# A change to a kernel

A Trainium2 kernel in raw Bass. Each change is traced through the code before it is run; then its result is given, and at the end why.

## The inputs

From the reference program:

~~~python
D_MODEL = 1024
BATCH = 1
SEQ = 256
DEPTH = 1
DEC_BATCH = 8
DEC_SEQ = 8
PAST_LEN = 2048
PAGE_SIZE = 128
RET_HEADS = 4
RET_DK = 128
RET_DV = 256
RET_QK = RET_HEADS * RET_DK
RET_V = RET_HEADS * RET_DV
ROPE_BASE = 10000.0
SSM_INNER = 2 * D_MODEL
SSM_HEADDIM = 64
SSM_HEADS = SSM_INNER // SSM_HEADDIM
SSM_GROUPS = 4
SSM_DSTATE = 128
CONV_WIDTH = 4
CONV_DIM = SSM_INNER + 2 * SSM_GROUPS * SSM_DSTATE
DT_MIN = 0.001
DT_MAX = 0.1
CHUNK = 128
N_EXPERTS = 32
TOP_K = 4
D_FF = D_MODEL
SWIGLU_LIMIT = 7.0
SWIGLU_ALPHA = 1.702
MOE_BLOCK = 128
EPS = 1e-6
IN_PROJ_DIM = 2 * RET_QK + 2 * RET_V + SSM_INNER + CONV_DIM + SSM_HEADS + 2 * D_MODEL
kernel_name = 'retnet_mamba2_gptoss_hybrid_step'
~~~

The reference program's inputs, by name, type and shape:

~~~text
x_prompt: float32 [1, 256, 1024]
x_sample: float32 [8, 8, 1024]
state_ret: float32 [1, 8, 4, 128, 256]
state_ssm: float32 [1, 8, 32, 64, 128]
state_conv: float32 [1, 8, 3, 3072]
norm_mix: float32 [1, 1024]
w_in: float32 [1, 1024, 10272]
ret_norm: float32 [1, 4, 256]
w_out_ret: float32 [1, 1024, 1024]
conv_w: float32 [1, 4, 3072]
conv_b: float32 [1, 3072]
dt_bias: float32 [1, 32]
a_log: float32 [1, 32]
d_skip: float32 [1, 32]
ssm_norm: float32 [1, 2048]
w_out_ssm: float32 [1, 2048, 1024]
w_out: float32 [1, 1024, 1024]
norm_ffn: float32 [1, 1024]
w_router: float32 [1, 1024, 32]
b_router: float32 [1, 32]
w_gate_up: float32 [1, 32, 1024, 2048]
b_gate_up: float32 [1, 32, 2048]
w_down: float32 [1, 32, 1024, 1024]
b_down: float32 [1, 32, 1024]
norm_final: float32 [1024]
~~~

## The kernel

This version passes the check below. Parts that the changes do not touch are left out, as marked.

~~~python
from contextlib import ExitStack, contextmanager
import math
import numpy as np
import concourse.bass as bass
from concourse import mybir
F32 = mybir.dt.float32
BF16 = mybir.dt.bfloat16
I32 = mybir.dt.int32
U32 = mybir.dt.uint32
ALU = mybir.AluOpType
ACT = mybir.ActivationFunctionType
AX = mybir.AxisListType
P = 128
D_MODEL = 1024
SEQ, DEC_BATCH, DEC_SEQ, PAST_LEN = 256, 8, 8, 2048
TOKENS = SEQ + DEC_BATCH * DEC_SEQ
TILES = 3
ROWS = (128, 128, 64)
# ... lines 19 to 21 left out
RET_HEADS, RET_DK, RET_DV = 4, 128, 256
# ... lines 23 to 28 left out
N_EXPERTS, TOP_K, D_FF = 32, 4, 1024
LIMIT, ALPHA = 7.0, 1.702
EPS = 1e-6
KT = D_MODEL // P
CH = 512
COL_Q, COL_V, COL_G, COL_Z = 0, 1024, 2048, 3072
COL_XBC = COL_Z + INNER
COL_DT = COL_XBC + CONV_DIM
# ... lines 37 to 44 stand in the diff
CHUNKS = 6
NOWHERE = float(1 << 20)
NEG = -1.0e30
# ... lines 48 to 50 left out
def constants():
# ... lines 52 to 57 left out
    scale = RET_DK ** -0.5
    def rows(a):
# ... lines 60 to 68 left out
    parts = {
# ... lines 70 to 83 left out
        "seq_cols": np.tile((np.arange(DEC_BATCH)[:, None] == np.arange(NS)[None] // DEC_SEQ).reshape(1, -1), (P, 1)),
        "cos": np.concatenate(list(np.cos(ang)), 1),
        "sin": np.concatenate(list(np.sin(ang)), 1),
        "k_decay": np.exp(lg[None] * (P - 1.0 - np.arange(P)[:, None])) * scale,
# ... lines 88 to 93 stand in the diff
                                np.where(np.arange(P)[None] // NS == np.arange(P)[:, None] // NS,
                                         SEQ + np.arange(P)[None] % NS, -1)], 1),
        "lanes": np.tile(np.arange(P)[None] % LANES, (P, 1)),
# ... lines 97 to 103 left out
    return np.ascontiguousarray(np.concatenate([np.asarray(a, f) for a in parts.values()], 1)), at, n
RET_GAMMA = [1.0 - 2.0 ** (-5.0 - h) for h in range(RET_HEADS)]
class Chain:
    def __init__(self, eng, sem):
        self.eng, self.sem, self.n, self.at = eng, sem, 0, 0
    def link(self, ins):
        ins.then_inc(self.sem, 1)
        self.n += 1
        self.eng.wait_ge(self.sem, self.at + self.n)
# ... lines 113 to 124 left out
def program(nc, x_all, cst, parc, rowp, norm_final, w_in, w_out_ret, w_out_ssm, w_out, w_router,
# ... lines 126 to 128 left out
    with ExitStack() as ctx:
        def sb(name, shape, dt=F32):
            return ctx.enter_context(nc.sbuf_tensor(name, shape, dt))
        def sem(name):
            return ctx.enter_context(nc.semaphore(name))
        CST = sb("CST", [P, CW])
        X = sb("X", [P, TILES, D_MODEL])
# ... lines 136 to 142 left out
        def const(name, width, r=P, start=0):
            return CST[0:r, C[name] + start:C[name] + start + width]
# ... lines 145 to 204 left out
        RMS = small(32)
# ... lines 206 to 221 left out
        squares, variance, deviation = sem("squares"), sem("variance"), sem("deviation")
# ... lines 223 to 263 left out
        def sync_mixer(sp):
            sp.dma_start(X[:, 0:2, :], x_all[0:SEQ, :].rearrange("(t p) d -> p t d", p=P)).then_inc(s_x, 16)
            sp.dma_start(X[0:NS, 2, :], x_all[SAMPLE, :]).then_inc(s_x, 16)
            sp.dma_start(CST[:, :], cst).then_inc(s_cst, 16)
            sp.dma_start(PARC[:, 0:736], parc).then_inc(s_par, 16)
            sp.dma_start(ROWP[:, :, :].rearrange("p a b -> p (a b)"), rowp.to_broadcast([P, 128])).then_inc(s_par, 16)
            sp.dma_start(WDT[:, :, :], w_cols(w_in, COL_DT, SSM_HEADS)).then_inc(s_wdt, 16)
            sp.dma_start(WR[:, :, :], w_cols(w_router, 0, N_EXPERTS)).then_inc(s_wdt, 16)
# ... lines 272 to 349 left out
        def tensor_mixer(pe):
# ... lines 351 to 499 left out
            def retain(t, banks, carried, open_end):
                r = ROWS[t]
                pe.wait_ge(score_ready, t + 1)
                for h in range(RET_HEADS):
                    out = banks[h // 2][0:r, RET_DV * (h % 2):RET_DV * (h % 2 + 1)]
                    v = QKV[0:r, t, 1024 + RET_DV * h:1024 + RET_DV * (h + 1)]
                    if open_end:
                        mm = pe.matmul(out, SM[0:r, h, 0:r], v, start=(h % 2 == 0), stop=False,
                                       skip_group_check=True)
# ... lines 509 to 536 left out
            for g in range(GROUPS):
                pe.matmul(PS[2 + g][0:NS, :], ZERO[:, 0:NS], ZERO[:, :], start=True, stop=False,
                          skip_group_check=True)
# ... lines 540 to 564 left out
            for n in range(6):
                mm = pe.matmul(PS[n][0:NS, :], ZERO[:, 0:NS], ZERO[:, :], start=False, stop=True,
                               skip_group_check=True)
# ... lines 568 to 622 left out
        def scalar_mixer(act, chain):
            summed = 0
            def square_sum(src, r, col, sink):
# ... lines 626 to 629 left out
                act.activation(sink, src, ACT.Square, accum_out=RMS[0:r, col:col + 1]).then_inc(squares, 1)
            act.sem_inc(raw_ready, 8)
            act.sem_inc(gate_evac, 8)
# ... lines 633 to 638 left out
            act.activation(RMS[:, 0:3], RMS[:, 0:3], ACT.Sqrt).then_inc(deviation, 1)
            with act.Fori(0, 3) as j:
                for s in range(2):
                    for m in range(4):
# ... lines 643 to 647 left out
                        act.activation(
                            raw[:, PROMPT_RAW + 1:RAW].rearrange("p (b i) -> p b i", b=DEC_BATCH)[:, :, TAPS - 1:],
                            PS[4 * s + m][:, SAMPLE].rearrange("p (b i) -> p b i", b=DEC_BATCH),
                            ACT.Copy).then_inc(raw_ready, 1)
                act.wait_ge(conv_done, j * 8 + 16)
                v = XBC[:, bass.ds(j * 8, 8), :]
                act.activation(v, v, ACT.Silu).then_inc(silu_xbc, 1)
            act.wait_ge(s_par, 32)
            act.activation(NA, a_log, ACT.Exp).then_inc(na_ready, 1)
            for place, (kind, i) in enumerate(BESIDE_QKV):
                if kind in ("x", "b", "qk"):
# ... lines 659 to 669 left out
                    act.activation(dst, src, ACT.Copy).then_inc(turn_evac, 1)
# ... lines 671 to 713 left out
            act.activation(RMS[:, 4:16], RMS[:, 4:16], ACT.Sqrt).then_inc(deviation, 1)
# ... lines 715 to 722 left out
            for t in range(TILES):
                r = ROWS[t]
                act.wait_ge(s_z_in, 16 * TILES)
                act.activation(Z[0:r, t, :], Z[0:r, t, :], ACT.Silu).then_inc(z_silu, 1)
# ... lines 727 to 732 left out
            act.activation(RMS[:, 16:28], RMS[:, 16:28], ACT.Sqrt).then_inc(deviation, 1)
            with act.Fori(0, 2) as j:
                for s in range(2):
                    for m in range(4):
                        act.wait_ge(gate_mm, j * 8 + (4 * s + m + 1))
                        act.activation(SG[:, bass.ds(j * 8 + (4 * s + m), 1), :].squeeze(1),
                                       PS[4 * s + m][:, 0:TOKENS], ACT.Sigmoid).then_inc(gate_evac, 1)
        def rms_of(dve, chain, lo, hi, width, nth, n_squares):
            v = RMS[:, lo:hi]
            dve.wait_ge(squares, n_squares)
            dve.tensor_scalar(v, v, 1.0 / width, EPS, ALU.mult, ALU.add).then_inc(variance, 1)
            dve.wait_ge(deviation, nth)
            chain.link(dve.reciprocal(v, v))
        def vector_mixer(dve, chain):
            dve.sem_inc(conv_done, 8)
            dve.sem_inc(upd_evac, 2)
            dve.sem_inc(sil_used, 2)
            dve.sem_inc(ob_evac, 4)
            dve.memset(RMS, 1.0).then_inc(rms_init, 1)
# ... lines 752 to 794 left out
            dve.tensor_scalar(CUM, ECUM, 1.0, None, ALU.add).then_inc(dt_w, 1)
# ... lines 796 to 806 left out
            def rotate(t):
# ... lines 808 to 817 left out
                dve.tensor_tensor(hi, parts[2], parts[3], ALU.add).then_inc(rotated, 1)
# ... lines 819 to 856 left out
            def weigh(u):
# ... lines 858 to 862 left out
                dve.tensor_tensor(v, v, cb.unsqueeze(1).to_broadcast([r, HPG, r]), ALU.mult).then_inc(wts_ready, 1)
            def spread(ap):
                return heads(ap, HPG, HEADDIM)
            def by_head(ap):
                return ap.rearrange("p (h n) -> p h n", h=HPG)
            def take(u):
# ... lines 869 to 872 left out
                if t == 2:
                    dve.tensor_tensor(XS[0:r, t, cols], XS[0:r, t, cols], PS[5][0:r, :], ALU.add).then_inc(y_evac, 1)
                    return
                chain.link(dve.tensor_tensor(XS[0:r, t, cols], XS[0:r, t, cols], PS[5][0:r, :], ALU.add))
                if t == 1:
# ... lines 878 to 882 left out
                    dve.tensor_tensor(SSM_PR[:, cols], SSM_PR[:, cols], PS[7][:, :], ALU.add).then_inc(y_evac, 1)
# ... lines 884 to 983 left out
            for n in range(8):
                dve.wait_ge(oa_mm, n + 1)
                dve.tensor_tensor(SG[:, n, :], SG[:, n, :], PS[n][:, 0:TOKENS], ALU.mult).then_inc(oa_evac, 1)
            dve.wait_ge(oa_evac, 8)
            with chain.fori(2, 4) as j:
                for s in range(2):
                    for m in range(2):
# ... lines 991 to 995 left out
                        dve.tensor_tensor(MERGED[:, bass.ds(j * 4 + i, 1), :].squeeze(1), a, b,
                                          ALU.add).then_inc(ob_evac, 1)
# ... lines 998 to 1005 left out
        def pool_mixer(pool, chain):
            pool.sem_inc(tails_done, 8)
# ... lines 1008 to 1073 left out
        CMP = region(32768, MAX_OVER * N_EXPERTS).rearrange("p (b e) -> p b e", e=N_EXPERTS)
        ROWS_OF = X[:, :, :].rearrange("p t n -> p (t n)")
        XG, ACTB, GLU, LIN = (ROWS_OF[:, 512 * n:512 * (n + 1)] for n in range(4))
        XTE, ACTT = (ROWS_OF[:, 512 * n:512 * (n + 1)].rearrange("p (q h n) -> p q h n", q=4, h=2) for n in (4, 5))
        YB, SILU = region(32768, 512), region(33280, 512)
        SPREAD = [region(33792 + 384 * s, 384) for s in range(2)]
# ... lines 1080 to 1083 left out
        def temp(n):
            nonlocal o
            o += n
            assert o <= 3072
            return TEMPS[:, o - n:o]
# ... lines 1089 to 1093 left out
        IDX8F = tiles(temp(24), 8)
# ... lines 1095 to 1099 left out
        MOVED = tiles(temp(96), 32)
        COUNT = temp(32)
        OVER_OF = temp(32)
        OVER_TO = temp(32)
        FIRST_OVER = temp(32)
        PICKED = temp(384).rearrange("p (t k e) -> p t k e", t=TILES, k=TOP_K)
        IN_COL = temp(12 * BLOCK_COLS).rearrange("p (t k n) -> p t k n", t=TILES, k=TOP_K)
        LANE_K = tiles(temp(12), 4)
# ... lines 1108 to 1117 stand in the diff
        TOKEN_F = temp(BLOCK_COLS)
        GATE_OF = temp(BLOCK_COLS)
        TOKEN = temp(BLOCK_COLS).bitcast(I32)
# ... lines 1121 to 1157 stand in the diff
            return w.rearrange("(h p q) n -> p h q n", h=2, q=4)[:, c // 2, 2 * (c % 2):2 * (c % 2) + 2, :]
        def down_rows(w, c):
            return w.rearrange("(h p q) n -> p h q n", h=2, q=4)[:, c, :, :]
        def up_slot(n):
            return RING[n % SLOTS].rearrange("p (q n) -> p q n", q=2)
# ... lines 1163 to 1210 stand in the diff
                sp.dma_start(y_out[TOK0[t]:TOK0[t] + r, :], OUT[0:r, t, :]).then_inc(s_y, 16)
            sp.wait_ge(s_y, 16 * TILES)
        def tensor_experts(pe):
# ... lines 1214 to 1255 left out
            def turn(src, bank, done):
                by_row = src.rearrange("p (c q) -> p q c", q=4)
                for q in range(4):
                    mm = pe.transpose(quads(bank)[:, q, :], by_row[:, q, :], ident)
                mm.then_inc(done, 1)
            def bias(bank, chosen, at):
# ... lines 1262 to 1268 stand in the diff
                        for h in range(2):
# ... lines 1270 to 1356 stand in the diff
                    at = 152 + 4 * h + n
                    act.dma_start(PARC[32 * n:32 * n + 32, 736 + 4 * h:740 + 4 * h],
# ... lines 1359 to 1361 left out
            for n in range(3):
                rows = slice(32 * n, 32 * n + 32)
                act.dma_start(BIAS_F32[rows, 0:2 * D_FF], b_gate_up).then_inc(s_bias, 16)
                act.dma_start(BIAS_F32[rows, 2 * D_FF:3 * D_FF], b_down).then_inc(s_bias, 16)
            for t in range(TILES):
                r = ROWS[t]
                act.wait_ge(x1_ready, 3 + t + 1)
                act.wait_ge(squares, 27 + t)
                act.activation(SQ[0:r, :], X[0:r, t, :], ACT.Square,
                               accum_out=RMS[0:r, 28 + t:29 + t]).then_inc(squares, 1)
            act.wait_ge(variance, 4)
# ... lines 1373 to 1411 stand in the diff
            for t in range(TILES):
                r = ROWS[t]
                dve.tensor_scalar(H2[0:r, t, :], X[0:r, t, :], RMS[0:r, 28 + t:29 + t], None,
                                  ALU.mult).then_inc(h2_ready, 1)
            for n in range(6):
                t, k0 = n // 2, 4 * (n % 2)
                r = ROWS[t]
                dve.wait_ge(turn3_mm, n + 1)
# ... lines 1420 to 1426 stand in the diff
            for t in range(TILES):
                r = ROWS[t]
# ... lines 1429 to 1447 left out
            dve.tensor_scalar(GATE[NS:P, 2, :], RMS[NS:P, 0:TOP_K], 0.0, None, ALU.mult).then_inc(gate_arg, 1)
# ... lines 1449 to 1458 left out
            for n in range(2, -(-TOKENS // LANES)):
                dve.scalar_tensor_tensor(RANK_DIV, RANK, float(LANES * n), RANK_DIV, ALU.is_ge, ALU.add)
                chain.link(dve.scalar_tensor_tensor(OVER_OF, COUNT, float(LANES * n), OVER_OF, ALU.is_gt, ALU.add))
# ... lines 1462 to 1479 stand in the diff
                ins = dve.tensor_tensor(IN_COL[:, t, :, :],
                                        const("blocks", BLOCK_COLS).unsqueeze(1).to_broadcast([P, TOP_K, BLOCK_COLS]),
                                        heads(BLOCK_K[:, t, :], TOP_K, BLOCK_COLS), ALU.is_equal)
            chain.link(ins)
            for t in range(TILES):
                dve.tensor_scalar(IN_BLOCK[:, t, :, 0, :], IN_COL[:, t, :, :], const("token", 1, P, t), None, ALU.mult)
                ins = dve.tensor_tensor(IN_BLOCK[:, t, :, 1, :], IN_COL[:, t, :, :],
                                        heads(GATE[:, t, :], TOP_K, BLOCK_COLS), ALU.mult)
            ins.then_inc(places_ready, 1)
# ... lines 1489 to 1548 stand in the diff
                                                   NF[0:r, CH * h:CH * (h + 1)], ALU.mult, ALU.mult)
                ins.then_inc(out_ready, 1)
        def pool_experts(pool, chain):
# ... lines 1552 to 1554 left out
            for n in range(1, 3):
# ... lines 1556 to 1559 left out
                for m in range(n, 3):
                    ins = pool.tensor_copy(BIAS[parts[m], :], BIAS_F32[parts[m], :])
# ... lines 1562 to 1587 stand in the diff
            sync_mixer(sp)
            sync_experts(sp)
# ... lines 1590 to 1667 left out
~~~

## The check

Each version is built for the chip and then run in the instruction-level simulator with its race detector on. The run must end, and the outputs must be finite and agree with the reference within bounds. A version can fail by a data race, a semaphore race, a deadlock, NaN or inf, wrong values, a read of memory that it has not written, or a refusal by the build. The simulator fills memory that was never written with NaN and refuses most reads of bytes that still belong to an earlier tile.

## Change 1, to the kernel above

~~~diff
--- before.py
+++ after.py
@@ -37,8 +37,8 @@
 COL_GATES = COL_DT + SSM_HEADS
 LANES = 64
 MAX_OVER = 20
-TAIL = 1 + MAX_OVER
-BLOCK_COLS = N_EXPERTS + MAX_OVER
+LOOP_COLS = 2 + MAX_OVER
+BLOCK_COLS = LOOP_COLS + N_EXPERTS - 1
 SLOTS = 8
 SLOT = 4096
 PHYS = (6, 7, 2, 3, 4, 5, 0, 1)
@@ -88,6 +88,8 @@
         "k_decay_s": rows(np.exp(lg[None] * (DEC_SEQ - 1.0 - loc[:, None])) * scale),
         "seq_rows": rows(np.arange(NS)[:, None] // DEC_SEQ == np.arange(DEC_BATCH)[None]),
         "experts": np.tile(np.arange(N_EXPERTS)[None], (P, 1)),
+        "first_col": np.tile(np.where(np.arange(N_EXPERTS) == 0, 0, LOOP_COLS - 1 + np.arange(N_EXPERTS))[None],
+                             (P, 1)),
         "blocks": np.tile(np.arange(BLOCK_COLS)[None], (P, 1)),
         "token": np.concatenate([(TOK0[t] + np.arange(P))[:, None] + 1 for t in range(TILES)], 1),
         "iota": np.concatenate([np.tile(np.arange(SEQ)[None], (P, 1)),
@@ -1108,10 +1110,11 @@
         BLOCK_K = tiles(temp(12), 4)
         GATE = tiles(temp(12), 4)
         GSUM = temp(3)
-        EXPERT_F = temp(TAIL)
-        EXPERT = temp(TAIL).bitcast(I32)
-        N_TAIL = temp(1).bitcast(I32)
-        SELECT = temp(TAIL // 2 + 1).bitcast(BF16)
+        EXPERT_F = temp(LOOP_COLS)
+        NO_MORE = temp(LOOP_COLS - 1)
+        NEXT = temp(LOOP_COLS - 1).bitcast(I32)
+        N_LOOP = temp(1).bitcast(I32)
+        SELECT = temp(LOOP_COLS // 2 + 1).bitcast(BF16)
         SELECT_OF = temp(N_EXPERTS // 2).bitcast(BF16)
         SELB = temp(LANES // 2).bitcast(BF16)
         EMPTY = temp(BLOCK_COLS)
@@ -1121,37 +1124,49 @@
         GATHER_AT = temp(1).bitcast(I32)
         h2_dram = nc.dram_tensor("normalized_rows", (TOKENS, D_MODEL), F32).ap()
         s_bias, s_nf, s_h2, s_rows = sem("biases_in"), sem("norm_final_in"), sem("h2_out"), sem("norm_rows_in")
+        s_first = [sem(f"slot_{n}_in_loop") for n in range(CHUNKS)]
         s_slot = [sem(f"slot_{n}_in") for n in range(SLOTS)]
-        gathered, s_y = sem("gathered"), sem("y_out_done")
+        s_last = sem("last_half_in")
+        s_y = sem("y_out_done")
         bias_ready, h2_ready, turn3_mm, h2t_ready, logits_mm = (
             sem("bias_ready"), sem("h2_ready"), sem("turn3_mm"), sem("h2t_ready"), sem("logits_mm"))
         taken_ready, rank_mm, acc_init, places_ready, lists_mm, lists_ready = (
             sem("taken_ready"), sem("rank_mm"), sem("acc_init"), sem("places_ready"), sem("lists_mm"),
             sem("lists_ready"))
         gate_arg, gate_exp = sem("gate_arg"), sem("gate_exp")
-        slot_used, spread_mm, act_turned, x_turned = (
-            sem("slot_used"), sem("spread_mm"), sem("act_turned"), sem("x_turned"))
-        x_ready, glu_ready, lin_ready, silu_ready, act_ready, actt_ready = (
-            sem("x_ready"), sem("glu_ready"), sem("lin_ready"), sem("silu_ready"), sem("act_ready"),
-            sem("actt_ready"))
-        y_ready, select_ready, spread_ready = sem("y_ready"), sem("select_ready"), sem("spread_ready")
-        end_squares, end_var, end_dev, out_ready = (
-            sem("end_squares"), sem("end_variance"), sem("end_deviation"), sem("out_ready"))
+        class Steps:
+            def __init__(self, part):
+                self.gathered, self.x_turned, self.x_ready = (
+                    sem(part + "gathered"), sem(part + "x_turned"), sem(part + "x_ready"))
+                self.slot_used, self.glu_ready, self.lin_ready, self.silu_ready = (
+                    sem(part + "slot_used"), sem(part + "glu_ready"), sem(part + "lin_ready"),
+                    sem(part + "silu_ready"))
+                self.act_ready, self.act_turned, self.actt_ready = (
+                    sem(part + "act_ready"), sem(part + "act_turned"), sem(part + "actt_ready"))
+                self.y_ready, self.spread_ready, self.spread_mm = (
+                    sem(part + "y_ready"), sem(part + "spread_ready"), sem(part + "spread_mm"))
+        loop, line = Steps("loop_"), Steps("line_")
+        select_ready = sem("select_ready")
+        end_mm, end_squares, end_var, end_dev, out_ready = (
+            sem("end_mm"), sem("end_squares"), sem("end_variance"), sem("end_deviation"), sem("out_ready"))
         xg_ready, index_set, index_seen = sem("xg_ready"), sem("index_set"), sem("index_seen")
         ACC = PS[0:5]
         G_BANK, L_BANK, Y_BANK = PS[5], PS[6], PS[7]
         LAST = N_EXPERTS - 1
-        LAST_CHUNK = CHUNKS * LAST
+        CHUNKS_ALL = CHUNKS * LAST
         def up_chunk(e):
-            return 0 if e == 0 else CHUNKS * e - 2
+            return {1: 0, 2: CHUNKS}.get(e, CHUNKS * e - 8)
         def down_chunk(e):
-            return CHUNKS * e + 8 if e < LAST - 1 else CHUNKS * e + 4
+            return {1: 4, LAST: CHUNKS_ALL - 2}.get(e, CHUNKS * e + 2)
         def up_done(e):
             return up_chunk(e) + 4
         def down_done(e):
             return down_chunk(e) + 2
         def landed(chunk):
-            return s_slot[chunk % SLOTS], 16 * (chunk // SLOTS + 1)
+            assert chunk >= CHUNKS
+            return s_slot[chunk % SLOTS], 16 * (chunk // SLOTS + (1 if chunk % SLOTS >= CHUNKS else 0))
+        def column(e):
+            return LOOP_COLS + e - 1
         def halves(bank):
             return bank[:, :].rearrange("p (q h n) -> p q h n", q=4, h=2)
         def up_rows(w, c):
@@ -1163,48 +1178,54 @@
         def down_slot(n):
             return RING[n % SLOTS].rearrange("p (q n) -> p q n", q=4)
         def sync_experts(sp):
+            def load_first(c, up, down, done):
+                if c < 4:
+                    sp.dma_start(up_slot(c), up_rows(up, c)).then_inc(done, 16)
+                else:
+                    sp.dma_start(down_slot(c), down_rows(down, c - 4)).then_inc(done, 16)
             def load(chunk):
-                for e in range(N_EXPERTS):
+                for e in range(2, N_EXPERTS):
                     if up_chunk(e) <= chunk < up_chunk(e) + 4:
                         c = chunk - up_chunk(e)
                         sp.dma_start(up_slot(chunk), up_rows(w_gate_up[e], c)).then_inc(s_slot[chunk % SLOTS], 16)
                         return
-                    if e < LAST and down_chunk(e) <= chunk < down_chunk(e) + 2:
+                    if down_chunk(e) <= chunk < down_chunk(e) + 2:
                         c = chunk - down_chunk(e)
-                        sp.dma_start(down_slot(chunk), down_rows(w_down[e], c)).then_inc(s_slot[chunk % SLOTS], 16)
+                        slot, rows = down_slot(chunk), down_rows(w_down[e], c)
+                        if chunk == CHUNKS_ALL - 1:
+                            sp.dma_start(slot[:, 0:2, :], rows[:, 0:2, :]).then_inc(s_slot[chunk % SLOTS], 16)
+                            sp.dma_start(slot[:, 2:4, :], rows[:, 2:4, :]).then_inc(s_last, 16)
+                        else:
+                            sp.dma_start(slot, rows).then_inc(s_slot[chunk % SLOTS], 16)
                         return
             sp.wait_ge(turn2_evac, 18)
-            load(0)
-            load(1)
+            for c in range(2):
+                load_first(c, w_gate_up[0], w_down[0], s_first[c])
             sp.wait_ge(ob_evac, 4 + 8)
-            for n in range(2, 6):
-                load(n)
+            for c in range(2, CHUNKS):
+                load_first(c, w_gate_up[0], w_down[0], s_first[c])
             sp.wait_ge(out_mm, 3)
-            load(6)
+            load(CHUNKS)
             sp.wait_ge(out_mm, 6)
-            load(7)
+            load(CHUNKS + 1)
             sp.wait_ge(h2_ready, TILES)
             sp.dma_start(h2_dram[0:SEQ, :].rearrange("(t p) d -> p t d", p=P), H2[:, 0:2, :]).then_inc(s_h2, 16)
             sp.dma_start(h2_dram[SAMPLE, :], H2[0:NS, 2, :]).then_inc(s_h2, 16)
             sp.wait_ge(s_h2, 32)
             sp.wait_ge(turn3_mm, 6)
             sp.dma_start(NF, norm_final.to_broadcast([P, D_MODEL])).then_inc(s_nf, 16)
-            for n in range(SLOTS, LAST_CHUNK):
-                sp.wait_ge(slot_used, n - SLOTS + 1)
-                load(n)
             sp.wait_ge(lists_ready, 1)
-            n_tail = sp.value_load(N_TAIL[0:1, 0:1], min_val=1, max_val=TAIL)
-            with sp.Fori(0, n_tail) as j:
-                e = sp.value_load(EXPERT[0:1, bass.ds(j, 1)], min_val=0, max_val=N_EXPERTS - 1)
+            n_loop = sp.value_load(N_LOOP[0:1, 0:1], min_val=1, max_val=1 + MAX_OVER)
+            with sp.Fori(0, n_loop) as j:
+                e = sp.value_load(NEXT[0:1, bass.ds(j, 1)], min_val=0, max_val=N_EXPERTS - 1)
                 up = w_gate_up[bass.ds(e, 1), :, :].squeeze(0)
                 down = w_down[bass.ds(e, 1), :, :].squeeze(0)
                 for c in range(CHUNKS):
-                    n = LAST_CHUNK + c
-                    sp.wait_ge(slot_used, j * CHUNKS + (n - CHUNKS + 1))
-                    if c < 4:
-                        sp.dma_start(up_slot(n), up_rows(up, c)).then_inc(s_slot[n % SLOTS], 16)
-                    else:
-                        sp.dma_start(down_slot(n), down_rows(down, c - 4)).then_inc(s_slot[n % SLOTS], 16)
+                    sp.wait_ge(loop.slot_used, j * CHUNKS + (c + 1))
+                    load_first(c, up, down, s_first[c])
+            for n in range(SLOTS, CHUNKS_ALL):
+                sp.wait_ge(line.slot_used, n - SLOTS + 1)
+                load(n)
             for t in range(TILES):
                 r = ROWS[t]
                 sp.wait_ge(out_ready, t + 1)
@@ -1262,7 +1283,7 @@
                 for h in range(2):
                     pe.matmul(bank[LANES * h:LANES * (h + 1), :], chosen, BIAS[0:96, at + CH * h:at + CH * (h + 1)],
                               start=True, stop=False, tile_position=(0, LANES * h))
-            def up_part(n, c):
+            def up_part(n, c, done):
                 for q in range(2):
                     x = XTE[:, 2 * (c % 2) + q, c // 2, :]
                     for bank, at in ((G_BANK, 0), (L_BANK, D_FF)):
@@ -1270,87 +1291,108 @@
                             mm = pe.matmul(bank[LANES * h:LANES * (h + 1), :], x,
                                            up_slot(n)[:, q, at + CH * h:at + CH * (h + 1)], start=False,
                                            stop=(c == 3 and q == 1), tile_position=(0, LANES * h))
-                mm.then_inc(slot_used, 1)
-            def down_part(n, c):
+                mm.then_inc(done, 1)
+            def down_part(n, c, done, rest=None):
                 for q in range(4):
+                    if q == 2 and rest is not None:
+                        pe.wait_ge(rest, 16)
                     for h in range(2):
                         mm = pe.matmul(Y_BANK[LANES * h:LANES * (h + 1), :], ACTT[:, q, c, :],
                                        down_slot(n)[:, q, CH * h:CH * (h + 1)], start=False,
                                        stop=(c == 1 and q == 3), tile_position=(0, LANES * h))
-                mm.then_inc(slot_used, 1)
-            def spread(s):
+                mm.then_inc(done, 1)
+            def spread(s, done=None):
                 for t in range(2):
                     for h in range(2):
                         rows = slice(LANES * h, LANES * (h + 1))
-                        pe.matmul(ACC[2 * t + h][:, :], SPREAD[s][rows, P * t:P * (t + 1)], YB[rows, :],
-                                  start=False, stop=True, skip_group_check=True)
-                return pe.matmul(ACC[4][:, :], SPREAD[s][:, 2 * P:3 * P], YB, start=False, stop=True,
-                                 skip_group_check=True)
+                        mm = pe.matmul(ACC[2 * t + h][:, :], SPREAD[s][rows, P * t:P * (t + 1)], YB[rows, :],
+                                       start=False, stop=True, skip_group_check=True)
+                        if done is not None:
+                            mm.then_inc(done, 1)
+                mm = pe.matmul(ACC[4][:, :], SPREAD[s][:, 2 * P:3 * P], YB, start=False, stop=True,
+                               skip_group_check=True)
+                if done is not None:
+                    mm.then_inc(done, 1)
+                return mm
             def one_hot(e):
                 return SELECT_OF[0:96, e:e + 1].to_broadcast([96, LANES])
+            pe.wait_ge(lists_ready, 1)
+            n_loop = pe.value_load(N_LOOP[0:1, 0:1], min_val=1, max_val=1 + MAX_OVER)
+            pe.wait_ge(bias_ready, 1)
+            with pe.Fori(0, n_loop) as j:
+                pe.wait_ge(loop.gathered, j * 16 + 16)
+                turn(XG, L_BANK, loop.x_turned)
+                pe.wait_ge(select_ready, j + 1)
+                bias(G_BANK, SELB[0:96, :], 0)
+                pe.wait_ge(loop.x_ready, j + 1)
+                bias(L_BANK, SELB[0:96, :], D_FF)
+                for c in range(4):
+                    pe.wait_ge(s_first[c], j * 16 + 16)
+                    up_part(c, c, loop.slot_used)
+                bias(Y_BANK, SELB[0:96, :], 2 * D_FF)
+                pe.wait_ge(loop.act_ready, j + 1)
+                turn(ACTB, G_BANK, loop.act_turned)
+                pe.wait_ge(loop.actt_ready, j + 1)
+                for c in range(2):
+                    pe.wait_ge(s_first[4 + c], j * 16 + 16)
+                    down_part(4 + c, c, loop.slot_used)
+                pe.wait_ge(loop.y_ready, j + 1)
+                pe.wait_ge(loop.spread_ready, j + 1)
+                spread(0).then_inc(loop.spread_mm, 1)
+            def turn_next_x(e):
+                pe.wait_ge(line.gathered, 16 * e)
+                if e >= 2:
+                    pe.wait_ge(line.lin_ready, e - 1)
+                turn(XG, L_BANK, line.x_turned)
+            def up(e):
+                if e >= 2:
+                    pe.wait_ge(line.actt_ready, e - 1)
+                bias(G_BANK, one_hot(e), 0)
+                pe.wait_ge(line.x_ready, e)
+                bias(L_BANK, one_hot(e), D_FF)
+                for c in range(4):
+                    n = up_chunk(e) + c
+                    if n < CHUNKS:
+                        pe.wait_ge(s_first[n], n_loop * 16 + 16)
+                    else:
+                        pe.wait_ge(*landed(n))
+                    up_part(n, c, line.slot_used)
             def down(e):
-                pe.wait_ge(actt_ready, e + 1)
-                if e >= 1:
-                    pe.wait_ge(y_ready, e)
+                pe.wait_ge(line.actt_ready, e)
+                if e >= 2:
+                    pe.wait_ge(line.y_ready, e - 1)
                 bias(Y_BANK, one_hot(e), 2 * D_FF)
                 for c in range(2):
-                    pe.wait_ge(*landed(down_chunk(e) + c))
-                    down_part(down_chunk(e) + c, c)
-            def combine(e):
-                pe.wait_ge(y_ready, e + 1)
-                pe.wait_ge(spread_ready, e + 1)
-                spread(e % 2).then_inc(spread_mm, 1)
-            pe.wait_ge(lists_ready, 1)
-            pe.wait_ge(bias_ready, 1)
-            pe.wait_ge(gathered, 16)
-            turn(XG, L_BANK, x_turned)
-            for e in range(LAST):
-                if e >= 1:
-                    pe.wait_ge(actt_ready, e)
-                bias(G_BANK, one_hot(e), 0)
-                pe.wait_ge(x_ready, e + 1)
-                bias(L_BANK, one_hot(e), D_FF)
-                for c in range(4):
-                    pe.wait_ge(*landed(up_chunk(e) + c))
-                    up_part(up_chunk(e) + c, c)
-                if e >= 1:
+                    n = down_chunk(e) + c
+                    if n < CHUNKS:
+                        pe.wait_ge(s_first[n], n_loop * 16 + 16)
+                    else:
+                        pe.wait_ge(*landed(n))
+                    down_part(n, c, line.slot_used, s_last if n == CHUNKS_ALL - 1 else None)
+            def turn_act(e):
+                pe.wait_ge(line.act_ready, e)
+                turn(ACTB, G_BANK, line.act_turned)
+            def combine(e, done=None):
+                pe.wait_ge(line.y_ready, e)
+                pe.wait_ge(line.spread_ready, e)
+                mm = spread(e % 2, done)
+                if done is None:
+                    mm.then_inc(line.spread_mm, 1)
+            turn_next_x(1)
+            up(1)
+            turn_act(1)
+            turn_next_x(2)
+            down(1)
+            for e in range(2, N_EXPERTS):
+                up(e)
+                if e >= 3:
                     down(e - 1)
-                pe.wait_ge(act_ready, e + 1)
-                turn(ACTB, G_BANK, act_turned)
-                if e < LAST - 1:
-                    pe.wait_ge(gathered, 16 * (e + 2))
-                    pe.wait_ge(lin_ready, e + 1)
-                    turn(XG, L_BANK, x_turned)
-                if e >= 1:
-                    combine(e - 1)
-            down(LAST - 1)
-            combine(LAST - 1)
-            n_tail = pe.value_load(N_TAIL[0:1, 0:1], min_val=1, max_val=TAIL)
-            with pe.Fori(0, n_tail) as j:
-                pe.wait_ge(gathered, j * 16 + 16 * (LAST + 1))
-                pe.wait_ge(lin_ready, j + LAST)
-                turn(XG, L_BANK, x_turned)
-                pe.wait_ge(select_ready, j + 1)
-                pe.wait_ge(actt_ready, j + LAST)
-                bias(G_BANK, SELB[0:96, :], 0)
-                pe.wait_ge(x_ready, j + LAST + 1)
-                bias(L_BANK, SELB[0:96, :], D_FF)
-                for c in range(4):
-                    n = LAST_CHUNK + c
-                    pe.wait_ge(s_slot[n % SLOTS], j * 16 + 16 * (n // SLOTS + 1))
-                    up_part(n, c)
-                pe.wait_ge(act_ready, j + LAST + 1)
-                turn(ACTB, G_BANK, act_turned)
-                pe.wait_ge(y_ready, j + LAST)
-                bias(Y_BANK, SELB[0:96, :], 2 * D_FF)
-                pe.wait_ge(actt_ready, j + LAST + 1)
-                for c in range(2):
-                    n = LAST_CHUNK + 4 + c
-                    pe.wait_ge(s_slot[n % SLOTS], j * 16 + 16 * (n // SLOTS + 1))
-                    down_part(n, c)
-                pe.wait_ge(y_ready, j + LAST + 1)
-                pe.wait_ge(spread_ready, j + LAST + 1)
-                spread(LAST % 2).then_inc(spread_mm, 1)
+                turn_act(e)
+                if e < LAST:
+                    turn_next_x(e + 1)
+                combine(e - 1)
+            down(LAST)
+            combine(LAST, end_mm)
         def scalar_experts(act, chain):
             for h in range(2):
                 for n in range(4):
@@ -1373,39 +1415,51 @@
             act.activation(RMS[:, 28:31], RMS[:, 28:31], ACT.Sqrt).then_inc(deviation, 1)
             act.wait_ge(gate_arg, 1)
             act.activation(GATE, GATE, ACT.Exp).then_inc(gate_exp, 1)
-            def silu():
-                act.activation(SILU, GLU, ACT.Silu, scale=ALPHA).then_inc(silu_ready, 1)
-            def act_out():
-                act.activation(ACTT, halves(G_BANK), ACT.Copy, scale=1.0 / ALPHA).then_inc(actt_ready, 1)
-            def y_block():
-                act.activation(YB, Y_BANK[:, :], ACT.Copy).then_inc(y_ready, 1)
-            for e in range(LAST):
-                act.wait_ge(glu_ready, e + 1)
-                silu()
-                if e >= 1:
-                    act.wait_ge(slot_used, down_done(e - 1))
-                    y_block()
-                act.wait_ge(act_turned, e + 1)
-                act_out()
-            act.wait_ge(slot_used, down_done(LAST - 1))
-            y_block()
-            n_tail = act.value_load(N_TAIL[0:1, 0:1], min_val=1, max_val=TAIL)
-            with act.Fori(0, n_tail) as j:
-                act.wait_ge(glu_ready, j + LAST + 1)
-                silu()
-                act.wait_ge(act_turned, j + LAST + 1)
-                act_out()
-                act.wait_ge(slot_used, j * CHUNKS + (LAST_CHUNK + 6))
-                y_block()
-                act.wait_ge(spread_mm, j + LAST + 1)
+            def silu(of):
+                act.activation(SILU, GLU, ACT.Silu, scale=ALPHA).then_inc(of.silu_ready, 1)
+            def act_out(of):
+                act.activation(ACTT, halves(G_BANK), ACT.Copy, scale=1.0 / ALPHA).then_inc(of.actt_ready, 1)
+            def y_block(of):
+                act.activation(YB, Y_BANK[:, :], ACT.Copy).then_inc(of.y_ready, 1)
+            act.wait_ge(lists_ready, 1)
+            n_loop = act.value_load(N_LOOP[0:1, 0:1], min_val=1, max_val=1 + MAX_OVER)
+            with act.Fori(0, n_loop) as j:
+                act.wait_ge(loop.glu_ready, j + 1)
+                silu(loop)
+                act.wait_ge(loop.act_turned, j + 1)
+                act_out(loop)
+                act.wait_ge(loop.slot_used, j * CHUNKS + 6)
+                y_block(loop)
+                act.wait_ge(loop.spread_mm, j + 1)
+            def y_out_of(e):
+                act.wait_ge(line.slot_used, down_done(e))
+                if e >= 2:
+                    act.wait_ge(line.spread_mm, e - 1)
+                y_block(line)
+            for e in range(1, N_EXPERTS):
+                act.wait_ge(line.glu_ready, e)
+                silu(line)
+                if e >= 3:
+                    y_out_of(e - 1)
+                act.wait_ge(line.act_turned, e)
+                act_out(line)
+                if e == 1:
+                    y_out_of(1)
+            act.wait_ge(squares, 30)
+            act.activation(RMS[:, 12:13], RMS[:, 28:29], ACT.Sqrt)
+            y_out_of(LAST)
             for t in range(TILES):
                 r = ROWS[t]
                 for h in range(2):
+                    act.wait_ge(end_mm, 2 * t + h + 1 if t < 2 else 5)
                     src = ACC[2 * t + h][:, :] if t < 2 else ACC[4][NS * h:NS * (h + 1), :]
                     act.activation(SINK[2 * t + h][0:r, :], src, ACT.Square,
                                    accum_out=RMS[0:r, 2 * t + h:2 * t + h + 1]).then_inc(end_squares, 1)
-            act.wait_ge(end_var, 1)
-            act.activation(RMS[:, 8:11], RMS[:, 8:11], ACT.Sqrt).then_inc(end_dev, 1)
+                if t >= 1:
+                    act.wait_ge(end_var, t)
+                    act.activation(RMS[:, 7 + t:8 + t], RMS[:, 7 + t:8 + t], ACT.Sqrt).then_inc(end_dev, 1)
+            act.wait_ge(end_var, TILES)
+            act.activation(RMS[:, 10:11], RMS[:, 10:11], ACT.Sqrt).then_inc(end_dev, 1)
         def vector_experts(dve, chain):
             rms_of(dve, chain, 28, 31, D_MODEL, 4, 30)
             dve.wait_ge(bias_ready, 1)
@@ -1420,7 +1474,7 @@
                 dve.tensor_tensor(H2T[:, k0:k0 + 4, TOK0[t]:TOK0[t] + r], quads(PS[n])[:, :, 0:r],
                                   heads(norm_ffn[:, k0:k0 + 4], 4, r), ALU.mult).then_inc(h2t_ready, 1)
             dve.memset(RANK, 0.0)
-            dve.memset(EXPERT_F[:, 0:1], float(LAST))
+            dve.memset(EXPERT_F[:, 0:1], 0.0)
             dve.tensor_scalar(SELECT_OF[0:96, :], const("experts", N_EXPERTS, 96), const("mod32", 1, 96), None,
                               ALU.is_equal)
             chain.link(dve.memset(CHOSEN, 0.0))
@@ -1462,18 +1516,18 @@
             dve.scalar_tensor_tensor(LANE, RANK_DIV, -float(LANES), RANK, ALU.mult, ALU.add)
             chain.link(dve.tensor_tensor_scan(OVER_TO, const("ones", N_EXPERTS), OVER_OF, 0.0, ALU.mult, ALU.add))
             chain.link(dve.tensor_tensor(FIRST_OVER, OVER_TO, OVER_OF, ALU.subtract))
-            chain.link(dve.scalar_tensor_tensor(FIRST_OVER, FIRST_OVER, float(LAST), const("experts", N_EXPERTS),
-                                                ALU.add, ALU.subtract))
+            chain.link(dve.tensor_tensor(FIRST_OVER, FIRST_OVER, const("first_col", N_EXPERTS), ALU.subtract))
             chain.link(dve.tensor_tensor(MOVED, RANK_DIV, FIRST_OVER.unsqueeze(1).to_broadcast([P, TILES, 32]),
                                          ALU.add))
             chain.link(dve.scalar_tensor_tensor(MOVED, RANK_DIV, 0.0, MOVED, ALU.is_gt, ALU.mult))
+            chain.link(dve.tensor_tensor(MOVED, MOVED, const("first_col", N_EXPERTS).unsqueeze(1).to_broadcast(
+                [P, TILES, 32]), ALU.add))
             for src, dst in ((LANE, LANE_K), (MOVED, BLOCK_K)):
                 for t in range(TILES):
                     ins = dve.tensor_tensor(PICKED[:, t, :, :], CHOSEN[:, t, :, :],
                                             src[:, t, :].unsqueeze(1).to_broadcast([P, TOP_K, N_EXPERTS]), ALU.mult)
                 chain.link(ins)
                 chain.link(dve.tensor_reduce(dst, PICKED, AX.X, ALU.add))
-            chain.link(dve.tensor_tensor(BLOCK_K, BLOCK_K, IDX8F[:, :, 0:TOP_K], ALU.add))
             for t in range(TILES):
                 dve.tensor_tensor(IN_LANE[:, t, :, :], const("lanes", P).unsqueeze(1).to_broadcast([P, TOP_K, P]),
                                   heads(LANE_K[:, t, :], TOP_K, P), ALU.is_equal)
@@ -1489,60 +1543,60 @@
             dve.wait_ge(s_h2, 32)
             chain.link(dve.tensor_tensor(CMP, OVER_TO.unsqueeze(1).to_broadcast([P, MAX_OVER, N_EXPERTS]),
                                          heads(const("blocks", MAX_OVER), MAX_OVER, N_EXPERTS), ALU.is_le))
-            chain.link(dve.tensor_reduce(EXPERT_F[:, 1:TAIL], CMP, AX.X, ALU.add))
-            dve.tensor_scalar(SELECT[0:96, 0:TAIL], EXPERT_F[0:96, :], const("mod32", 1, 96), None, ALU.is_equal)
-            dve.tensor_scalar(EXPERT[0:1, :], EXPERT_F[0:1, :], float(N_EXPERTS - 1), None, ALU.min)
-            dve.tensor_scalar(N_TAIL[0:1, :], OVER_TO[0:1, N_EXPERTS - 1:N_EXPERTS], 1.0, None, ALU.add)
+            chain.link(dve.tensor_reduce(EXPERT_F[:, 1:1 + MAX_OVER], CMP, AX.X, ALU.add))
+            chain.link(dve.memset(EXPERT_F[:, 1 + MAX_OVER:], float(N_EXPERTS)))
+            dve.tensor_scalar(SELECT[0:96, 0:LOOP_COLS], EXPERT_F[0:96, :], const("mod32", 1, 96), None, ALU.is_equal)
+            chain.link(dve.tensor_scalar(NO_MORE[0:1, :], EXPERT_F[0:1, 1:], float(N_EXPERTS), -float(LAST),
+                                         ALU.is_ge, ALU.mult))
+            dve.tensor_tensor(NEXT[0:1, :], EXPERT_F[0:1, 1:], NO_MORE[0:1, :], ALU.add)
+            dve.tensor_scalar(N_LOOP[0:1, :], OVER_TO[0:1, N_EXPERTS - 1:N_EXPERTS], 1.0, None, ALU.add)
             dve.wait_ge(lists_mm, 1)
             dve.tensor_copy(GATE_OF, PS[5][:, BLOCK_COLS:2 * BLOCK_COLS])
             chain.link(dve.tensor_scalar(EMPTY, PS[5][:, 0:BLOCK_COLS], 0.0, NOWHERE, ALU.is_equal, ALU.mult))
             chain.link(dve.scalar_tensor_tensor(TOKEN_F, PS[5][:, 0:BLOCK_COLS], -1.0, EMPTY, ALU.add, ALU.add))
             dve.tensor_scalar(TOKEN, TOKEN_F, 2.0, const("half", 1), ALU.mult, ALU.add).then_inc(lists_ready, 1)
             dve.wait_ge(lists_ready, 1)
-            def x_out():
+            def x_out(of):
                 weight = norm_rows.unsqueeze(3).to_broadcast([P, 4, 2, LANES])
-                dve.tensor_tensor(XTE, halves(L_BANK), weight, ALU.mult).then_inc(x_ready, 1)
-            def limits(done):
-                dve.tensor_scalar(GLU, G_BANK[:, :], LIMIT, None, ALU.min).then_inc(glu_ready, 1)
-                dve.tensor_scalar(LIN, L_BANK[:, :], LIMIT, -LIMIT, ALU.min, ALU.max).then_inc(lin_ready, 1)
-                dve.wait_ge(lin_ready, done)
-                dve.wait_ge(silu_ready, done)
-                dve.scalar_tensor_tensor(ACTB, LIN, 1.0, SILU, ALU.add, ALU.mult).then_inc(act_ready, 1)
-            def spread_of(s, token, gate):
+                dve.tensor_tensor(XTE, halves(L_BANK), weight, ALU.mult).then_inc(of.x_ready, 1)
+            def limits(of, done):
+                dve.tensor_scalar(GLU, G_BANK[:, :], LIMIT, None, ALU.min).then_inc(of.glu_ready, 1)
+                dve.tensor_scalar(LIN, L_BANK[:, :], LIMIT, -LIMIT, ALU.min, ALU.max).then_inc(of.lin_ready, 1)
+                dve.wait_ge(of.lin_ready, done)
+                dve.wait_ge(of.silu_ready, done)
+                dve.scalar_tensor_tensor(ACTB, LIN, 1.0, SILU, ALU.add, ALU.mult).then_inc(of.act_ready, 1)
+            def spread_of(of, s, token, gate):
                 dve.tensor_scalar(SPREAD[s], const("iota", 3 * P), token, gate, ALU.is_equal,
-                                  ALU.mult).then_inc(spread_ready, 1)
+                                  ALU.mult).then_inc(of.spread_ready, 1)
             dve.wait_ge(s_rows, 128)
-            dve.wait_ge(x_turned, 1)
-            x_out()
-            for e in range(LAST):
-                if e >= 2:
-                    dve.wait_ge(spread_mm, e - 1)
-                spread_of(e % 2, TOKEN_F[:, e:e + 1], GATE_OF[:, e:e + 1])
-                dve.wait_ge(slot_used, up_done(e))
-                limits(e + 1)
-                if e < LAST - 1:
-                    dve.wait_ge(x_turned, e + 2)
-                    x_out()
-            n_tail = dve.value_load(N_TAIL[0:1, 0:1], min_val=1, max_val=TAIL)
-            with dve.Fori(0, n_tail) as j:
-                dve.wait_ge(spread_mm, j + LAST)
+            n_loop = dve.value_load(N_LOOP[0:1, 0:1], min_val=1, max_val=1 + MAX_OVER)
+            with dve.Fori(0, n_loop) as j:
                 dve.tensor_copy(SELB[0:96, :],
                                 SELECT[0:96, bass.ds(j, 1)].to_broadcast([96, LANES])).then_inc(select_ready, 1)
-                spread_of(LAST % 2, TOKEN_F[:, bass.ds(j + LAST, 1)], GATE_OF[:, bass.ds(j + LAST, 1)])
-                dve.wait_ge(x_turned, j + LAST + 1)
-                x_out()
-                dve.wait_ge(slot_used, j * CHUNKS + (LAST_CHUNK + 4))
-                limits(j + LAST + 1)
-                dve.wait_ge(spread_mm, j + LAST + 1)
+                dve.wait_ge(loop.x_turned, j + 1)
+                x_out(loop)
+                spread_of(loop, 0, TOKEN_F[:, bass.ds(j, 1)], GATE_OF[:, bass.ds(j, 1)])
+                dve.wait_ge(loop.slot_used, j * CHUNKS + 4)
+                limits(loop, j + 1)
+                dve.wait_ge(loop.spread_mm, j + 1)
+            for e in range(1, N_EXPERTS):
+                dve.wait_ge(line.x_turned, e)
+                x_out(line)
+                if e >= 3:
+                    dve.wait_ge(line.spread_mm, e - 2)
+                spread_of(line, e % 2, TOKEN_F[:, column(e):column(e) + 1], GATE_OF[:, column(e):column(e) + 1])
+                dve.wait_ge(line.slot_used, up_done(e))
+                limits(line, e)
             dve.wait_ge(s_nf, 16)
-            dve.wait_ge(end_squares, 6)
-            chain.link(dve.tensor_tensor(RMS[:, 8:11], RMS[:, 0:6].rearrange("p (t h) -> p t h", h=2)[:, :, 0],
-                                         RMS[:, 0:6].rearrange("p (t h) -> p t h", h=2)[:, :, 1], ALU.add))
-            dve.tensor_scalar(RMS[:, 8:11], RMS[:, 8:11], 1.0 / D_MODEL, EPS, ALU.mult, ALU.add).then_inc(end_var, 1)
-            dve.wait_ge(end_dev, 1)
-            chain.link(dve.reciprocal(RMS[:, 8:11], RMS[:, 8:11]))
-            for t in range(TILES):
-                r = ROWS[t]
+            for t in range(TILES):
+                r = ROWS[t]
+                dve.wait_ge(end_squares, 2 * t + 2)
+                chain.link(dve.tensor_tensor(RMS[:, 8 + t:9 + t], RMS[:, 2 * t:2 * t + 1],
+                                             RMS[:, 2 * t + 1:2 * t + 2], ALU.add))
+                dve.tensor_scalar(RMS[:, 8 + t:9 + t], RMS[:, 8 + t:9 + t], 1.0 / D_MODEL, EPS,
+                                  ALU.mult, ALU.add).then_inc(end_var, 1)
+                dve.wait_ge(end_dev, t + 1)
+                chain.link(dve.reciprocal(RMS[:, 8 + t:9 + t], RMS[:, 8 + t:9 + t]))
                 for h in range(2):
                     src = ACC[2 * t + h][:, :] if t < 2 else ACC[4][NS * h:NS * (h + 1), :]
                     ins = dve.scalar_tensor_tensor(OUT[0:r, t, CH * h:CH * (h + 1)], src, RMS[0:r, 8 + t:9 + t],
@@ -1562,26 +1616,29 @@
                 if n == 1:
                     chain.link(ins)
             ins.then_inc(bias_ready, 1)
-            def gather(index):
+            def gather(of, index):
                 pool.indirect_dma_start(out=XG, out_offset=None, in_=h2_dram.rearrange("t (h n) -> (t h) n", h=2),
                                         in_offset=bass.IndirectOffsetOnAxis(ap=index, axis=0),
-                                        bounds_check=2 * TOKENS - 1, oob_is_err=False).then_inc(gathered, 16)
+                                        bounds_check=2 * TOKENS - 1, oob_is_err=False).then_inc(of.gathered, 16)
             pool.wait_ge(acc_init, 1)
             pool.memset(XG, 0.0).then_inc(xg_ready, 1)
             pool.wait_ge(s_h2, 32)
             pool.wait_ge(xg_ready, 1)
             pool.wait_ge(lists_ready, 1)
-            gather(TOKEN[:, 0:1])
-            for e in range(1, LAST):
-                pool.wait_ge(x_turned, e)
-                gather(TOKEN[:, e:e + 1])
-            n_tail = pool.value_load(N_TAIL[0:1, 0:1], min_val=1, max_val=TAIL)
-            with pool.Fori(0, n_tail) as j:
-                pool.wait_ge(x_turned, j + LAST)
-                pool.tensor_copy(GATHER_AT, TOKEN[:, bass.ds(j + LAST, 1)]).then_inc(index_set, 1)
+            gather(loop, TOKEN[:, 0:1])
+            n_loop = pool.value_load(N_LOOP[0:1, 0:1], min_val=1, max_val=1 + MAX_OVER)
+            with pool.Fori(0, n_loop) as j:
+                pool.wait_ge(loop.x_turned, j + 1)
+                pool.tensor_copy(GATHER_AT, TOKEN[:, bass.ds(j + 1, 1)]).then_inc(index_set, 1)
                 pool.wait_ge(index_set, j + 1)
                 pool.sem_inc(index_seen, 1)
-                gather(GATHER_AT)
+                gather(loop, GATHER_AT)
+            pool.wait_ge(loop.gathered, n_loop * 16 + 16)
+            pool.sem_inc(index_seen, 1)
+            for e in range(1, N_EXPERTS):
+                if e >= 2:
+                    pool.wait_ge(line.x_turned, e - 1)
+                gather(line, TOKEN[:, column(e):column(e) + 1])
         block = ctx.enter_context(nc.Block())
         @block.sync
         def _(sp):
~~~

### Trace

1. The diff, in order.
   - Constants: `LOOP_COLS` = 22, `BLOCK_COLS` 52 → 53; new constant `first_col`.
   - Temps: `EXPERT` gives way to `NO_MORE` and `NEXT`; `N_TAIL` becomes `N_LOOP`; `SELECT` and `EXPERT_F` grow.
   - Semaphores: `s_first` (6), `s_last`, two `Steps` sets (`loop`, `line`), `end_mm`; new chunk numbering and `landed`.
   - Sync: first loads on `s_first`, dynamic loop before the straight line, last chunk split in two.
   - Tensor: `up_part`, `down_part` and `spread` take a semaphore; loop first, then experts 1 to 31.
   - Scalar: the same reorder, a Sqrt into `RMS[:, 12:13]`, per-tile end norms.
   - Vector: column mapping through `first_col`, `NEXT`, reordered loops, per-tile end.
   - Pool: gathers per part, one extra gather at the loop's end.

2. Columns. Expert 0's first block gets `first_col` 0; expert e ≥ 1 gets 21+e, and `column(e)` = 22+e−1 = 21+e, so expert 31 has 52, inside 53. For `RANK_DIV` = 0, `MOVED` is 0 + `first_col`. For `RANK_DIV` = 1 it is 1 + `OVER_TO − OVER_OF − first_col` + `first_col`, so overflow block i lands in column 1+i. With 20 overflow blocks the top is column 20, and 21 stays empty. Removing the `IDX8F` add is matched by adding `first_col` before `PICKED`; each dependent op is linked.

3. Does `NEXT` name the right expert? `EXPERT_F[0]` = 0. Columns 1 to 20 count `OVER_TO <= i`, giving the owner of block i, or 32 beyond the total. Column 21 is set to 32 by a linked memset. `NO_MORE` is −31 where the value is ≥ 32, so `NEXT` = 1 there. With no overflow, `n_loop` = 1 and `NEXT[0]` = 1; with 20, trips 0 to 19 load the overflow experts and trip 20 loads expert 1. `NO_MORE` row 0 is written and linked before the add reads it; later linked vector work precedes `lists_ready`. `SELECT` has 24 bf16 places for 22.

4. Ring through the loop. Sync trip j waits `loop.slot_used` ≥ 6j+c+1, then loads slot c. Tensor trip j waits `s_first[c]` ≥ 16j+16 and increments `slot_used` once per chunk, four up and two down. After the loop `s_first[c]` reaches 16·n_loop+16, what `up(1)` and `down(1)` wait for. Each slot has only one load in flight, so no partial completions mix.

5. Straight-line chunk order. `up_chunk`: 1→0, 2→6, 3→10, 4→16, 31→178. `down_chunk`: 1→4, 2→14, 3→20, 30→182, 31→184. Tensor order is up1, down1, up2, up3, down2, up4, down3, …, up31, down30, down31: chunks 0–3, 4–5, 6–9, 10–13, 14–15, 16–19, and so on to 185. Thus `slot_used` counts equal chunk ends, and `up_done(3)` = 14, `down_done(2)` = 16 are right.
   `landed(6)` is slot 6 at 16; `landed(8)` is slot 0 at 16, its first `s_slot` increment; `landed(185)` is slot 1 at 16·23, from chunks 9, 17, …, 185, which are 23 loads. The split half covers q 2 and 3 under `s_last`, and `down_part` waits at q = 2. Load n waits `line.slot_used` ≥ n−7, the release of chunk n−8.

6. Banks inside the loop. `turn(XG, L_BANK)` on trip j: LIN was read before `act_ready` j, which tensor awaited. `bias(G_BANK)`: `act_out` closed by `actt_ready`. `bias(Y_BANK)` is now issued before `act_ready`; could it hit `y_block` of trip j−1? Tensor waited `loop.y_ready` ≥ j in that trip, so no. Reuse of `SELB`, `SPREAD[0]` and `ACTB` is closed by `dve.wait_ge(loop.spread_mm, j + 1)`, of `YB` by scalar's same wait.

7. The seam. Line semaphores start at zero, with guards missing at e = 1. Tensor's loop end followed `actt_ready`, `y_ready` and `act_ready`, so banks 5, 6 and 7 are free. `x_out(line)` overwrites XTE after vector awaited the last `loop.spread_mm`. Scalar's first `y_out_of(1)` follows its own `spread_mm` wait.

8. Pool. Could the extra gather cross the first line gather on XG? Trip n_loop−1 gathers column n_loop, empty and out of bounds throughout, once `x_turned` reaches n_loop. Then `pool.wait_ge(loop.gathered, n_loop * 16 + 16)` matches the 1+n_loop gathers. Rewriting `GATHER_AT` in trip j+1 needs `x_turned` ≥ j+2, which tensor gives only after the earlier gather's full count. Line gather e waits `x_turned` e−1. The loop's largest index, 21, is inside 53.

9. Straight-line waits, e = 1, 3, 31. At e = 1, `turn_next_x(2)` waits gather 2 (after `x_turned` 1) and `lin_ready` 1, both supplied before `down(1)` is needed. At e = 3 scalar does silu, then `y_out_of(2)` needing 16 uses and `spread_mm` 1; tensor's `down(2)` and the earlier `combine(1)` give both before `turn_act(3)`. `ACTT` of e = 3 is written after `down(2)`'s count; `SPREAD[1]` at e = 3 after `spread_mm` 1. At 31, `y_out_of(30)` needs 184 uses and `spread_mm` 29; then act_turned 31, then 186 uses and `spread_mm` 30 from `combine(30)`. No cycle appears.

10. Does the end norm read a bank still being written? `combine(LAST, end_mm)` increments after each accumulator in order; scalar awaits 1, 2, 3, 4, then 5 for bank 4. The Trainium skill's TensorE page states that matmuls complete in program order. Vector reads banks 0 and 1 after `end_dev` 1, issued after scalar finished bank 3, so scalar's remaining read is bank 4; banks 2 and 3 follow `end_dev` 2. Bank 4 is read by vector after six squares. The Sqrt columns 7+t are 8 and 9, then 10, matching vector's 8+t. Wait order: end_var 1 precedes end_dev 1 on both sides.
    `SINK` and `OUT` may now be written while the last spread matmuls still read `SPREAD[1]` and `YB`; their placement is on left-out lines. `ACTT` and the ring, at least, have no readers then.

11. `RMS[:, 12:13]` is a scratch write reading column 28, settled by vector before `lists_ready`, which scalar awaited; columns 0–5 and 8–10 are separate. New temps add 1+21+1+4+12 = 39 words in the printed lines; the total against 3072 cannot be formed. Semaphores grow by 21; the total is left out.

12. Nothing printed yields a failure. The riskiest new access is `up(1)` reading slots filled by a dynamic load, closed by `pe.wait_ge(s_first[n], n_loop * 16 + 16)`; the unseen placement of `SINK` and `OUT` and the space totals leave some doubt. The forecast is a pass.

Verdict before the run: it passes the check (chance of passing: 80 in 100).

### Result

The version passed the check. It also gave the right result on a Trainium2 chip.

## Why change 1 passed

A near version deadlocked:

~~~text
DeadlockException: Deadlock detected!
simulate(): machine quiescent with 17 timeline(s) still parked — deadlock:
  Core 0: PE waits for DVE, DVE waits for PE.
  The program has branches, so an instruction said to be still to come may never run.
  Core 0: PE is stuck at I-2706 (Matmult, kernel.py:1280): line_act_ready (Sem238) is 3 and must be >= 4. DVE I-7229 (TensorScalarPtr, kernel.py:1571) would add 1, but comes 4 instructions after I-7223, where DVE is stuck; 27 more instructions would add to it.
  Core 0: DVE is stuck at I-7223 (TensorScalarPtr
~~~

From that version to this one:

~~~diff
--- before.py
+++ after.py
@@ -1391,9 +1391,5 @@
                 if e < LAST:
                     turn_next_x(e + 1)
-                if e >= 4:
-                    combine(e - 2)
-                if e == 2:
-                    combine(1)
-            combine(LAST - 1)
+                combine(e - 1)
             down(LAST)
             combine(LAST, end_mm)
~~~

The easiest place to break is the position of `combine` against the vector engine's reuse of `SPREAD`. In trip e, vector runs `dve.wait_ge(line.spread_mm, e - 2)` before `spread_of` and `limits`, and only `limits` raises `line.act_ready`, for which `turn_act(e)` waits. So `combine(e - 2)` must stand before `turn_act(e)` in tensor's order. `combine(e - 1)` at the end of every trip does this: trip 3 issues `combine(2)`, which brings `spread_mm` to 2 before `turn_act(4)`.

The near version had `if e == 2: combine(1)` and `if e >= 4: combine(e - 2)`. Trip 3 combined nothing, and trip 4 put `combine(2)` after `turn_act(4)`. Only one `spread_mm` increment stood ahead, while vector needed 2 at e = 4.

The message fits: PE is stuck with `line_act_ready` at 3, needing 4, and 27 further increments remain, which are experts 5 to 31. DVE is stuck at a TensorScalarPtr, 4 instructions before the one that would add. That is likely `spread_of`; the message as printed breaks off before naming its semaphore.

The rule comes from the code: the tensor work that frees a buffer must precede the tensor wait that depends on that buffer's refill.

The trace in hindsight. Step 9 decided it: at e = 3 it paired `y_out_of(2)` with "the earlier combine(1)" and took `SPREAD[1]` "after spread_mm 1", the lag the near version breaks one trip later. It did not run e = 4, nor say that `turn_act(e)` itself depends on `combine(e - 2)`; step 12 named the ring seam as the riskiest access instead. Recounts hold: 23 loads into slot 1, 186 chunks, 39 words, 21 more semaphores. Steps 10, 11 and 12 left `SINK`, `OUT` and the space totals open on left-out lines; the build and the checked run show no refusal and no race there, and the chip run gave the right result.

To carry over. When a change moves the matmul that releases a double-buffered operand in an unrolled pipeline, count its semaphore at the first trips with special conditions. Check that each release is issued before the same engine's wait on work that needs it.
